# A change to a kernel

A Trainium2 kernel in raw Bass. Each change is traced through the code before it is run; then its result is given, and at the end why.

## The inputs

From the reference program:

~~~python
D_MODEL = 1024
BATCH = 1
SEQ = 256
DEPTH = 2
BRANCH_WIDTH = D_MODEL // 2
N_BRANCHES = 4
ATT_HEADS = 8
ATT_KV_HEADS = 2
ATT_HEAD_DIM = BRANCH_WIDTH // ATT_HEADS
ROT_DIM = ATT_HEAD_DIM // 4
ROPE_THETA = 500000.0
IDX_HEADS = 4
IDX_HEAD_DIM = 64
INDEX_TOPK = 256
Q_BLOCK = 128
RWKV_HEAD = 64
RWKV_HEADS = BRANCH_WIDTH // RWKV_HEAD
RWKV_DECAY_LORA = 32
RWKV_A_LORA = 32
RWKV_GATE_LORA = 96
RWKV_GN_EPS = 64e-5
POOL_WINDOWS = (2, 4, 8, 16)
POOL_GROUPS = len(POOL_WINDOWS)
POOL_GROUP_DIM = BRANCH_WIDTH // POOL_GROUPS
RET_HEADS = 8
RET_KEY_DIM = BRANCH_WIDTH // 2 // RET_HEADS
RET_VALUE_DIM = BRANCH_WIDTH // RET_HEADS
RET_CHUNK = 128
RET_THETA = 10000.0
RET_GN_EPS = 1e-6
D_FF = 4 * D_MODEL
NORM_EPS = 1e-5
A_COLS = (ATT_HEADS * ATT_HEAD_DIM, ATT_KV_HEADS * ATT_HEAD_DIM, ATT_KV_HEADS * ATT_HEAD_DIM,
          IDX_HEADS * IDX_HEAD_DIM, IDX_HEAD_DIM, IDX_HEADS)
C_COLS = (BRANCH_WIDTH,)
N_A = sum(A_COLS)
N_B = sum(B_COLS)
N_C = sum(C_COLS)
def setup_inputs(seed=0):
    out = dict(first_inputs(seed))
    for name, value in second_inputs(seed + 1).items():
        if name != "x":
            out[name + "_2"] = value
    return out
def setup_inputs(seed=0):
    import zlib
    import numpy as np
    out = dict(_drawn_inputs(seed))
    spreads = {}
    factors = {'rwkv_w2': 2.946,
     'rwkv_a0': 2.865,
     'rwkv_k_k': 2.706,
     'norm_mix_2': 6.007,
     'norm_ffn_2': 4.68,
     'gdn_a_log_2': 3.624,
     'gdn_o_norm_2': 8.0,
     'mla_q_norm_2': 8.0,
     'mla_kv_norm_2': 8.0,
     'final_norm_2': 2.958}
    for name, (base, spread) in spreads.items():
        noise = np.random.default_rng([zlib.crc32(name.encode()), seed]).standard_normal(out[name].shape)
        drawn = base * np.exp(spread * noise) if base else spread * noise
        out[name] = jnp.asarray(drawn.astype(out[name].dtype))
    for name, factor in factors.items():
        out[name] = (out[name] * factor).astype(out[name].dtype)
    return out
~~~

## The kernel

This version passes the check below. Parts that the changes do not touch are left out, as marked.

~~~python
from collections import defaultdict
from contextlib import ExitStack
from itertools import islice
import numpy as np
import concourse.bass as bass
from concourse import mybir
F32 = mybir.dt.float32
F32R = mybir.dt.float32r
U32 = mybir.dt.uint32
I32 = mybir.dt.int32
ALU = mybir.AluOpType
ACT = mybir.ActivationFunctionType
AX = mybir.AxisListType
P = 128
S = 256
TT = S // P
D = 1024
KD = D // P
DEPTH = 2
BW = 512
KB = BW // P
CH = 64
DFF = 4096
A0, B0, C0, D0, G0 = 0, 1092, 2788, 3300, 4836
TOPK = 64
RAW = 3
NEXP = 16384
NKEY = 128
PH, PK = 8, 16
EARLY, EARLY_ROUTER = 32, 24
STAGING, EARLY_SLOTS = 4, 3
# ... lines 32 to 38 stand in the diff
MOD_STEPS = FIRST_STEPS + MLP_STEPS
MOD_GROUPS = (((0, 0), (0, 1), (0, 4), (0, 5), (1, 0), (1, 1)), ((0, 2), (0, 3), (1, 2), (1, 3), (1, 4), (1, 5)))
BIG = 1e30
FILL = -1e38
TAKEN = -3e38
CONST_COLS = [("ident", 128), ("bones", 128), ("ones", 128), ("rot_att", 128), ("rot_ret", 128), ("rot_moba", 128),
              ("rot_mla", 128), ("mask_heads", 256), ("ident_heads", CH), ("lower_heads", CH), ("upper_in", 128), ("tri01", 128),
              ("tri_fill", 128), ("tri_bias", 128), ("causal_bias1", 256), ("heads_bias", CH),
              ("iota", 128), ("freq", 4), ("pool_first", 64)]
CONST_AT, _at = {}, 0
for _name, _n in CONST_COLS:
    CONST_AT[_name] = (_at, _n)
    _at += _n
NCONST = _at
def rotation(period, rot):
    m = np.zeros((P, P), np.float32)
    half = rot // 2
    for base in range(0, P, period):
        for i in range(half):
            m[base + half + i, base + i] = -1.0
            m[base + i, base + half + i] = 1.0
    return m
def constants():
    c = np.zeros((P, NCONST), np.float32)
    def put(name, a):
        at, n = CONST_AT[name]
        c[:, at:at + n] = a
    i = np.arange(P)
    same = (i[:, None] // CH) == (i[None, :] // CH)
    upper_in = (i[:, None] <= i[None, :]) & same
    lower_in = (i[:, None] >= i[None, :])
    put("ident", np.eye(P))
    put("bones", same)
    put("ones", 1.0)
    put("rot_att", rotation(64, 16))
    put("rot_ret", rotation(32, 32))
    put("rot_moba", rotation(128, 128))
    put("rot_mla", rotation(64, 64))
    row, col = i[:, None] % CH, np.arange(CH)[None, :]
    put("mask_heads", np.concatenate([-1.0 * (row < col), row <= col, row < col, row <= col], 1))
# ... lines 79 to 122 left out
        self.uses[name] += 1
        return self.uses[name] > buffers
    def freed(self, name, buffers):
        return self.uses[name] - buffers
def positive(n):
    return not isinstance(n, int) or n > 0
def two_stacks(nc, io, out):
    ctx = ExitStack()
    with ctx:
        sems = {}
        def sem(name):
            if name not in sems:
                sems[name] = ctx.enter_context(nc.semaphore(name))
            return sems[name]
        address = {}
        def sb(name, shape, dt=F32):
            t = ctx.enter_context(nc.sbuf_tensor(name, shape, dt))[(slice(None),) * len(shape)]
            address[name] = nc.sbuf_base - 4 * int(np.prod(shape[1:]))
            return t
        def rounded(name, over, first, shape):
            t = nc.alloc_sbuf_tensor_at(name, shape, F32R, offset=address[over] + 4 * first)
            return t[(slice(None),) * len(shape)]
        arena = sb("arena", [P, 32768])
        ring_all = sb("ring", [P, RING * 1024 + AHEAD])
        ring = ring_all[:, 0:RING * 1024].rearrange("p (b n) -> p b n", n=1024)
        xT = sb("xT", [P, KD, S])
        hT = sb("hT", [P, KD, S])
        cst = sb("cst", [P, NCONST])
        small = sb("small", [P, 128])
        cond = sb("cond", [P, 8])
        sb("before_less", [P, 16])
        less_plain = sb("less_plain", [P, P])
        mod = sb("mod", [P, DEPTH, MOD])
        tab = sb("tab", [P, 2, 2, S])
        wT = sb("wT", [P, 2, S])
        sb("before_selT", [P, 80])
        selT = sb("selT", [P, 4, S])
        uT_all = sb("uT", [P, 2048 + AHEAD])
        uT = uT_all[:, 0:2048].rearrange("p (a n) -> p a n", n=1024)
        vec = sb("vec", [P, 4, P])
# ... lines 163 to 169 stand in the diff
        less = rounded("less", "less_plain", 0, [P, P])
        h_low = rounded("h_low", "hT", 0, [P, KD, S])
        t_high, t_low = rounded("t_high", "hT", 0, [P, KD, S]), rounded("t_low", "ring", 6 * 1024 + AHEAD, [P, KD, S])
        PB = [ctx.enter_context(nc.psum_tensor(f"bank{i}", [P, 512], F32)) for i in range(8)]
        def C(name):
            at, n = CONST_AT[name]
            return cst[:, at:at + n]
        def area(at, *dims):
            n = int(np.prod(dims))
            v = arena[:, at:at + n]
            if len(dims) == 2:
                v = v.rearrange("p (a b) -> p a b", b=dims[1])
            if len(dims) == 3:
                v = v.rearrange("p (a b c) -> p a b c", b=dims[1], c=dims[2])
            if len(dims) == 4:
                v = v.rearrange("p (a b c d) -> p a b c d", b=dims[1], c=dims[2], d=dims[3])
            return v
        MU_ROWS = slice(VEC1["mu_r"][0], VEC1["mu_ga"][0] + 1)
        def keep_col(l, name, j):
            at = 48 + 16 * l + VEC1["mu_" + name][0] + j - VEC1["mu_r"][0]
            return small[:, at:at + 1]
        def vcol(tile, rows, name, j=0):
            return vec[:, tile, rows[name][0] + j:rows[name][0] + j + 1]
        G_ROWS, A_ROWS = slice(0, 96), slice(96, P)
        LORA = [(name, j) for j in range(4) for name in ("w2", "a2")] + [("g2", j) for j in range(4)]
        units = []
        tiles = {}
        stage_units = {}
        def unit_of(src, rows, k, n, dup=1):
            return [(rows, k, n * d, n, src, n * dup) for d in range(dup)]
        def tile(label, unit_list, n):
            tiles[label] = (len(tiles), len(units), len(unit_list), n)
            units.extend(unit_list)
        def columns(w, c0, n, dup=1):
            return unit_of(w[:, c0:c0 + n].rearrange("(k p) n -> p k n", p=P), P, w.shape[0] // P, n, dup)
        def parts(w, total, *spans):
            out, at = [], 0
            for c0, n in spans:
                out.append((P, KD, at, n, w[:, c0:c0 + n].rearrange("(k p) n -> p k n", p=P), total))
                at += n
# ... lines 210 to 410 left out
        ST = uT[:, 0, 0:256].rearrange("p (a b) -> p a b", b=CH)
        RHS = uT[:, 0, 512:768].rearrange("p (a b) -> p a b", b=CH)
        US = uT[:, 1, 0:256].rearrange("p (a b) -> p a b", b=CH)
        STMP = uT[:, 1, 512:768].rearrange("p (a b) -> p a b", b=CH)
# ... lines 415 to 422 left out
        res_s = area(12544 + BACK, 4, S)
        up_t = area(13568 + BACK, 32, S)
        rstd = selT[:, 0, :]
        HIGH = 4
        weight_high = rounded("weight_high", "arena", 21760, [P, HIGH, 1024])
        weight_low = rounded("weight_low", "ring", 0, [P, RING, 1024])
        hidden_high = rounded("hidden_high", "arena", 25856 + AHEAD, [P, KD, S])
        first_weight_high = rounded("first_weight_high", "arena", 0, [P, HIGH, 1024])
        first_high, first_low = rounded("first_high", "uT", AHEAD, [P, KD, S]), rounded("first_low", "arena", 30080 + AHEAD, [P, KD, S])
        second_low = rounded("second_low", "arena", 27904 + AHEAD, [P, KD, S])
        early_high, early_low = rounded("early_high", "arena", 21760, [P, EARLY_SLOTS, 1024]), rounded("early_low", "ring", 2 * 1024, [P, EARLY_SLOTS + 1, 1024])
        LOW_AT = (0, 1, 3)
        g_high, g_low = rounded("g_high", "ring", 6 * 1024 + AHEAD, [P, KD, S]), rounded("g_low", "hT", 0, [P, KD, S])
        gate_highs = [rounded("gate_high0", "arena", 2048, [P, 1024]), rounded("gate_high1", "arena", 7680, [P, 1024]),
                      rounded("gate_high2", "ring", 5 * 1024, [P, 1024])]
# ... lines 438 to 442 left out
        up_high = rounded("up_high", "arena", AHEAD, [P, 32, S])
        up_low = rounded("up_low", "arena", 13568 + BACK, [P, 32, S])
# ... lines 445 to 495 left out
        one_d = uT[:, 0, :].rearrange("p (b t e) -> p b t e", b=2, t=4)
        one_p = uT[:, 1, :].rearrange("p (b t e) -> p b t e", b=2, t=4)
# ... lines 498 to 621 left out
        mod_w = [area(W0 + 3904, 2, 1024), uT]
        mod_sum = [arena[:, at:at + 1024] for at in (W0 + 8608, W0 + 9632, *(8192 + AHEAD + 1024 * i for i in range(4)))]
# ... lines 624 to 664 left out
        def _(eng):
# ... lines 666 to 672 left out
            def stream(label, moving, tokens=False, width=S):
# ... lines 674 to 678 left out
                for u in range(count):
# ... lines 680 to 682 left out
                    if tokens:
                        for tt in range(TT):
                            for i in range(k):
                                ins = eng.matmul(ps[:, tt * P:tt * P + n], moving(i)[:, tt * P:tt * P + P], wv[:, i, :],
                                                 start=(i == 0), stop=(i == k - 1))
                    else:
                        for i in range(k):
                            ins = eng.matmul(ps[0:n, 0:width], wv[:, i, :], moving(u * 8 + i),
                                             start=(u == 0 and i == 0), stop=(u == count - 1 and i == k - 1))
                    ins.then_inc(sem("unit_done"), 1)
            def stream_split(label, high, low, ready=(None, None), unit_ready=None):
# ... lines 694 to 697 left out
                for u in range(count):
# ... lines 699 to 705 left out
                    for part, (w, x) in enumerate(((wl, high), (wh, low), (wh, high))):
                        for i in range(k):
                            if part < 2 and ready[part]:
                                eng.wait_ge(sem(ready[part]), pe.next(ready[part]))
                            ins = eng.matmul(PB[t % BANKS][:, 0:S], w[:, i, :], x[:, u * 8 + i, :],
                                             start=(u == 0 and part == 0 and i == 0),
                                             stop=(u == count - 1 and part == 2 and i == k - 1))
                    ins.then_inc(sem("unit_done"), 1)
            def stream_gate(label):
# ... lines 715 to 722 left out
                for part, (w, x) in enumerate(((wl, g_high), (wh, g_low), (wh, g_high))):
                    for i in range(KD):
                        if q % GATES == 0 and part == 0:
                            eng.wait_ge(sem("g_high"), pe.next("g_high"))
                        if q % GATES == 0 and part == 1 and i % 2 == 0:
                            eng.wait_ge(sem("g_low"), pe.next("g_low"))
                        ins = eng.matmul(PB[t % BANKS][:, 0:S], w[:, i, :], x[:, i, :], start=(part == 0 and i == 0),
                                         stop=(part == 2 and i == KD - 1))
# ... lines 731 to 1168 left out
            def early_turn(l, n, k):
                if k == 0:
                    eng.wait_ge(sem(f"u_full{n % 2}"), 16 * (n // 2 + 1) + U_SLOT * l)
                if k % 4 == 0 and n > EARLY_ROUTER:
                    eng.wait_ge(sem("uH_ready"), 2 * n - 1 + k // 4 + 2 * NKEY * l)
# ... lines 1174 to 1179 left out
            def early_rest(l, n):
                for q in range(2):
                    eng.wait_ge(sem("uH_ready"), 2 * n + q + 1 + 2 * NKEY * l)
                    eng.matmul(early_bank(n, q)[:, :], less, early_high[:, n % EARLY_SLOTS, q * 512:q * 512 + 512],
                               start=False, stop=True, skip_group_check=True).then_inc(sem("u_rest"), 1)
            def early_products(l, n):
# ... lines 1186 to 1189 left out
                products = [(part, moving, k) for part, moving in ((high, second_low), (high, hidden_high), (low, hidden_high))
                            for k in range(KD)]
                for i, (part, moving, k) in enumerate(products):
                    ins = eng.matmul(PB[6 + n % 2][:, 0:S], part[:, k * P:k * P + P], moving[:, k, :], start=(i == 0),
                                     stop=(i == len(products) - 1))
                ins.then_inc(sem("exp_mm"), 1)
            def early_score(l, n, k):
                if k == 0:
                    eng.wait_ge(sem("uH_ready"), 2 * n + 2 + 2 * NKEY * l)
                    if positive(n - 1 + NKEY * l):
                        eng.wait_ge(sem("gelu_done"), n - 1 + NKEY * l)
                ins = eng.matmul(PB[6 + n % 2][:, 0:S], early_uT(n, k, k + 1), hT[:, k, :], start=(k == 0), stop=(k == KD - 1))
                if k == KD - 1:
                    ins.then_inc(sem("exp_mm"), 1)
            def gate_matrices(l):
                base = 64 * l
                def group(n):
                    b = n % 2
                    eng.wait_ge(sem("one_rows"), n + (1 + base))
                    eng.wait_ge(sem("pool_rows"), n + (1 + base))
                    if n >= 2:
                        eng.wait_ge(sem("gate_ev"), n - 1 + base)
                    for j in range(4):
                        ins = eng.matmul(PB[b][:, j * P:j * P + P], one_p[:, b, j, :], one_d[:, b, j, :],
                                         start=True, stop=True)
                    ins.then_inc(sem("gate_mm"), 1)
                for n in range(EARLY_ROUTER, EARLY):
                    for k in range(KD):
                        group(8 * (n - EARLY_ROUTER) + k)
                        early_score(l, n, k)
                        if n + 1 < EARLY:
                            early_turn(l, n + 1, k)
            def expert_tiles(l):
                base, fbase, lbase = NKEY * l, NKEY * l + EARLY, FULL * l
                def score(i, f):
                    b = f % 2
                    eng.wait_ge(sem("uH_ready"), i * 12 + (2 * f + 2 + 2 * fbase))
                    if positive(i * 6 + (f + fbase - 1)):
                        eng.wait_ge(sem("gelu_done"), i * 6 + (f + fbase - 1))
                    products = [(part, moving, k) for part, moving in ((0, t_high), (0, t_low), (1, t_high)) for k in range(KD)]
                    for n, (part, moving, k) in enumerate(products):
                        if part == 1 and k % 4 == 0:
# ... lines 1232 to 1238 stand in the diff
                    b = j % 2
                    if first:
                        eng.wait_ge(sem("gate_ev"), 64 * (l + 1))
                    for q in range(2):
                        chunks = [(c, slice(c * P, c * P + P)) for c in range(4 * q, 4 * q + 4)]
                        eng.wait_ge(sem("wH_ready"), i * 8 + (j + 1 + base))
                        eng.wait_ge(sem("vH_ready"), i * 16 + (2 * j + q + 1 + 2 * base))
                        for c, d in chunks:
                            eng.matmul(expert_sum(c), v_high[:, d], w_high[:, b, :], start=first and c % 2 == 0, stop=False,
                                       skip_group_check=True)
                        eng.wait_ge(sem("wL_ready"), i * 8 + (j + 1 + base))
                        for c, d in chunks:
                            eng.matmul(expert_sum(c), v_high[:, d], w_low[:, b, :], start=False, stop=False, skip_group_check=True)
                        eng.wait_ge(sem("vL_ready"), i * 16 + (2 * j + q + 1 + 2 * base))
                        for c, d in chunks:
                            ins = eng.matmul(expert_sum(c), v_low[:, j % 4, d], w_high[:, b, :], start=False,
                                             stop=last and c % 2 == 1, skip_group_check=True)
                        ins.then_inc(sem("v_free"), 1)
                def eight(i):
                    for j in range(8):
                        if j in FULL_AT:
                            score(i, FULL_AT[j])
                        if j or not isinstance(i, int) or i:
                            combine(i, j - 1, first=isinstance(i, int) and i == 0 and j == 1)
                eight(0)
                with eng.Fori(1, 15) as i:
                    eight(i)
                eight(15)
                combine(15, 7, last=True)
            def gdn(l, fill):
                def projects(n):
                    for label in islice(fill, n):
                        project(label)
                eng.wait_ge(sem("gdn_sq"), pe.next("gdn_sq"))
                for j in range(8):
                    ins = eng.matmul(PB[4 + j // 2][:, (j % 2) * S:(j % 2) * S + S], C("ones"), gsq[:, j, :],
                                     start=True, stop=True)
                ins.then_inc(sem("gdn_products"), 1)
                projects(sum(GDN_SUMS))
                eng.wait_ge(sem("gdn_tensor_in"), pe.next("gdn_tensor_in"))
# ... lines 1279 to 1492 left out
        def _(eng):
            act = Counts()
            copied = [0]
            def evac(label, dest, func=ACT.Copy, **kw):
# ... lines 1497 to 1517 left out
            def indexer_keys(label):
# ... lines 1519 to 1521 left out
                eng.activation(ki_t[0:CH, 0, :], ps[0:CH, 0:S], ACT.Copy)
                eng.activation(ki_t[CH:P, 0, :], ps[0:CH, 0:S], ACT.Copy)
                eng.activation(wi_rows[CH:CH + 4, :], ps[CH:CH + 4, 0:S], ACT.Copy).then_inc(sem("evac"), 1)
            def raw_of(k, raw, gains):
                eng.activation(raw[:, k, 0:S], xT[:, k, :], ACT.Copy, scale=gains[:, k:k + 1]).then_inc(sem("raw_ready"), 1)
# ... lines 1527 to 1551 left out
            def projected(label):
# ... lines 1553 to 1556 left out
                elif label[0] == "pool":
                    evac(label, oC[:, label[2], :], ACT.Copy, scale=vcol(label[1], VEC1, "pool_scale", label[2]))
# ... lines 1559 to 1571 left out
                elif label[0][0] == "s":
                    kind, l, j = label
                    evac(label, place_of(label), ACT.Copy, scale=keep_col(l, kind[1:], j)[0:tiles[label][3]])
                else:
                    evac(label, place_of(label), ACT.Silu if label[0] in ("rg", "z") else ACT.Copy)
            def gate_rounded(l, q):
                if q < GATES:
# ... lines 1579 to 1582 left out
                    eng.activation(gate_high(q), ring[:, slot_of[n], :], ACT.Copy).then_inc(sem("gate_high"), 1)
            def gates_ahead(l, j):
                if j == 3:
                    eng.wait_ge(sem("unit_done"), tiles["rv", l, 0][1])
                if 3 <= j < 3 + KD:
                    eng.activation(g_high[:, j - 3, :], hT[:, j - 3, :], ACT.Copy).then_inc(sem("g_high"), 1)
# ... lines 1589 to 1592 left out
            def attention_parts(jobs, moba=False):
# ... lines 1594 to 1598 left out
                def columns(j):
# ... lines 1600 to 1603 left out
                    eng.activation(probsT[:, j % 2, 0:job["ns"]], turn_bank(j, moba)[:, 0:job["ns"]],
                                   ACT.Copy).then_inc(sem("pT_ready"), 1)
                def outputs(j):
                    job = jobs[j]
                    eng.wait_ge(sem("pv_mm"), act.next("pv_mm"))
                    eng.activation(job["dest"], turn_bank(j, moba)[job["rows"], 256:384],
                                   ACT.Copy).then_inc(sem("pv_out"), 1)
# ... lines 1611 to 1625 left out
            def head_inverse(turned, fill):
                for k in range(6):
                    for g in range(2):
                        eng.wait_ge(sem("sq_mm"), act.next("sq_mm"))
                        if k < 5:
                            eng.activation(turned[:, 4 * g:4 * g + 4, :].rearrange("p a b -> p (a b)"), PB[5 + 2 * g][:, 0:S],
                                           ACT.Copy).then_inc(sem("sq_by_scalar"), 1)
# ... lines 1633 to 1665 left out
            def retention(l, fill):
                for pair in range(4):
                    projected(next(fill))
                    eng.wait_ge(sem("ret_out_mm"), act.next("ret_out_mm", 2))
                    eng.activation(oD[:, pair, :], PB[4 + pair % 2][:, 0:S], ACT.Copy).then_inc(sem("ret_out_ev"), 1)
                group_roots(islice(fill, FILL_NORM))
            def rwkv(l, fill):
                for half in range(2):
                    for label in islice(fill, FILL_PLACED[half]):
                        projected(label)
                    for u in range(4):
                        eng.wait_ge(sem("block_mm"), act.next("block_mm"))
                        eng.activation(TOK[:, 2 * u:2 * u + 2, :, :].rearrange("p a b c -> p (a b c)"),
                                       PB[5 + 2 * (u % 2)][:, 0:6 * CH], ACT.Copy).then_inc(sem("tok_ev"), 1)
                    head_inverse(HT, fill)
                    for c in range(2):
# ... lines 1682 to 1684 left out
                        eng.activation(US.rearrange("p a b -> p (a b)"), PB[5][:, 0:S], ACT.Copy).then_inc(sem("u_ev"), 1)
# ... lines 1686 to 1689 left out
                        eng.activation(YT[:, :, t0:t0 + CH], PB[6][:, 0:S].rearrange("p (a b) -> p a b", b=CH),
                                       ACT.Copy).then_inc(sem("y_ev"), 1)
                group_roots(fill)
            def rounded_hidden(norm, high):
                for k in range(KD):
                    eng.wait_ge(sem("h_ready"), KD * norm + k + 1)
                    eng.activation(high[:, k, :], hT[:, k, :], ACT.Copy).then_inc(sem("hidden_high"), 1)
            high_made = [0]
            def weights_high(label, ahead=HIGH - 1):
                end = min(split_end(label) + ahead, split_end(last_in_parts(label)))
                for q in range(high_made[0], end):
# ... lines 1701 to 1705 left out
                    eng.activation(high_of(n)[:, 0:size], ring[:, slot_of[n], 0:size],
                                   ACT.Copy).then_inc(sem("weight_high"), 1)
# ... lines 1708 to 1726 left out
            def gdn(fill):
# ... lines 1728 to 1772 left out
                for b in range(8):
                    eng.wait_ge(sem("uw_mm"), act.next("uw_mm"))
                    eng.activation(uw_t[:, b, :], PB[4 + b % 4][:, 0:S], ACT.Copy).then_inc(sem("uw_ev"), 1)
                exps, columns, outputs = attention_parts(moba_jobs(), moba=True)
                for c in range(4):
# ... lines 1778 to 1783 left out
                    ins = eng.activation(mix_t[:, 0:4, CH * c:CH * c + CH],
                                         PB[5][:, 0:S].rearrange("p (a b) -> p a b", b=CH), ACT.Copy)
# ... lines 1786 to 1804 left out
            def experts(l):
# ... lines 1806 to 1813 left out
                for tt in range(TT):
                    for b in range(4):
                        eng.wait_ge(sem("key_mm"), act.next("key_mm"))
                        eng.activation(key_t[:, tt, 4 * b:4 * b + 4, :].rearrange("p a b -> p (a b)"), PB[4 + b][:, :],
                                       ACT.Copy).then_inc(sem("key_ev"), 1)
# ... lines 1819 to 1834 left out
                for i in range(3):
                    ins = eng.activation(selT[:, i, :], PB[i][:, 0:S], ACT.Copy)
                ins.then_inc(sem("pickT_ev"), 1)
            def early_high_part(l, n):
                for q in range(2):
# ... lines 1840 to 1842 left out
                    eng.activation(early_high[:, n % EARLY_SLOTS, q * 512:q * 512 + 512], early_bank(n, q)[:, :],
                                   ACT.Copy).then_inc(sem("uH_ready"), 1)
            def early_low_part(l, n):
                for q in range(2):
                    eng.wait_ge(sem("u_rest"), 2 * n + q + 1 + 2 * EARLY_ROUTER * l)
                    eng.activation(early_low[:, LOW_AT[n % EARLY_SLOTS], q * 512:q * 512 + 512], early_bank(n, q)[:, :],
                                   ACT.Copy).then_inc(sem("early_low"), 1)
            def early_columns(l, n, q):
                eng.wait_ge(sem("u_turned"), 2 * n + q + 1 + 2 * NKEY * l)
                if n < EARLY_ROUTER + 2:
                    eng.wait_ge(sem("exp_mm"), EARLY_ROUTER - EARLY_SLOTS + 2 * (n - EARLY_ROUTER) + 1 + NKEY * l)
                else:
                    eng.wait_ge(sem("exp_mm"), n - 1 + NKEY * l)
                eng.activation(early_uT(n, 4 * q, 4 * q + 4), PB[4 + q][:, :], ACT.Copy).then_inc(sem("uH_ready"), 1)
            def early_gelu(l, n):
                eng.wait_ge(sem("exp_mm"), n + 1 + NKEY * l)
                if n >= STAGING:
                    eng.wait_ge(sem(f"e_stored{n % STAGING}"), 16 * (n // STAGING + EARLY // STAGING * l))
                eng.activation(staging(n), PB[6 + n % 2][:, 0:S], ACT.Gelu).then_inc(sem("gelu_done"), 1)
            def gate_matrices(l):
                base = 64 * l
                for n in range(EARLY_ROUTER, EARLY):
                    for k in range(KD):
                        g = 8 * (n - EARLY_ROUTER) + k
                        eng.wait_ge(sem("gate_mm"), g + (1 + base))
                        if g == 63:
                            u_high(l, 0, 0, 1)
                        eng.activation(arena[:, g * 512:g * 512 + 512], PB[g % 2][:, :], ACT.Copy).then_inc(sem("gate_ev"), 1)
                        if k % 4 == 3 and n + 1 < EARLY:
                            early_columns(l, n + 1, k // 4)
                        if n == EARLY - 1 and k in (2, 4, 6):
                            turned_high(l, k // 2 - 1)
                        if g == 62:
                            u_high(l, 0, 0, 0)
                    if n + 1 < EARLY:
                        early_gelu(l, n)
            def turned_high(l, n):
                eng.wait_ge(sem("h_turned"), 256 * (l + 1))
                eng.activation(hidden_part(t_high, n), hidden_part(h_turned, n), ACT.Copy).then_inc(sem("hH_ready"), 1)
# ... lines 1882 to 1888 stand in the diff
                    eng.wait_ge(sem(f"v_full{j % 4}"), i * 32 + (16 * (j // 4 + 1) + 512 * l))
                    for q in range(2):
                        d = slice(q * 512, q * 512 + 512)
                        if positive(i * 16 + (2 * j + q - 1 + 2 * base)):
                            eng.wait_ge(sem("v_free"), i * 16 + (2 * j + q - 1 + 2 * base))
                        eng.activation(v_high[:, d], ring[:, 2 + j % 4, d], ACT.Copy).then_inc(sem("vH_ready"), 1)
                def activate(i, j):
                    b = j % 2
                    if j in FULL_AT:
                        eng.wait_ge(sem("exp_mm"), i * 6 + (FULL_AT[j] + 1 + fbase))
                    if positive(i * 16 + (2 * j - 2 + 2 * base)):
                        eng.wait_ge(sem("v_free"), i * 16 + (2 * j - 2 + 2 * base))
                    if j in FULL_AT:
                        eng.activation(gelu[:, b, :], PB[6 + FULL_AT[j] % 2][:, 0:S], ACT.Gelu).then_inc(sem("gelu_done"), 1)
                    eng.wait_ge(sem("weighed"), i * 8 + (j + 1 + base))
                    eng.activation(w_high[:, b, :], gelu[:, b, :], ACT.Copy).then_inc(sem("wH_ready"), 1)
                    if not (isinstance(i, int) and i == 0 and j == 0):
                        values_high(i, j)
                def eight(i):
                    for j in range(8):
                        if j + 1 in FULL_AT and not (isinstance(i, int) and i == 0 and j == 0):
                            eng.wait_ge(sem("exp_mm"), i * 6 + (FULL_AT[j + 1] + fbase))
                            for q in range(2):
                                u_high(l, i, FULL_AT[j + 1], q)
                        activate(i, j)
                eng.wait_ge(sem("exp_mm"), NKEY * l + EARLY)
                turned_high(l, H_PARTS - 1)
                early_gelu(l, EARLY - 1)
                eng.wait_ge(sem("one_rows"), 64 * (l + 1))
                eng.wait_ge(sem("pool_rows"), 64 * (l + 1))
                values_high(0, 0)
                eight(0)
                with eng.Fori(1, 15) as i:
                    eight(i)
                eight(15)
            eng.wait_ge(sem("rows_zero"), 1)
            layer_rows(eng, 1)
            for b in range(4):
                eng.wait_ge(sem("x_ready"), act.next("x_ready"))
                eng.activation(square[:, 2 * b:2 * b + 2, :], xT[:, 2 * b:2 * b + 2, :], ACT.Square).then_inc(sem("sq_ready"), 2)
            eng.wait_ge(sem("x_turned"), 5)
            eng.activation(vec[:, :, :].rearrange("p a b -> p (a b)"), PB[6][:, :], ACT.Copy).then_inc(sem("vec_ready"), 1)
            eng.activation(less, C("ident"), ACT.Copy, scale=-1.0)
            for l in range(DEPTH):
# ... lines 1933 to 1964 left out
                for j in range(DFF // P):
# ... lines 1966 to 1975 left out
                    eng.activation(up_high[:, j, :], up_t[:, j, :], ACT.Copy).then_inc(sem("up_high"), 1)
# ... lines 1977 to 2016 left out
            for q in range(2):
                eng.wait_ge(sem("out_mm"), act.next("out_mm"))
                eng.activation(out_t[:, 0, q * 512:q * 512 + 512], PB[q][:, :], ACT.Copy).then_inc(sem("out_ready"), 1)
        @block.gpsimd
        def _(eng):
# ... lines 2022 to 2054 left out
            def means(l):
                n = S + 16
                for g in range(4):
# ... lines 2058 to 2068 left out
                    tt_(pooled[:, g, :], pooled[:, g, :], x, ALU.subtract).then_inc(sem("pool_step"), 1)
# ... lines 2070 to 2073 left out
                    ins = tt_(pooled[:, g, 0:16], pooled[:, g, 0:16], x[:, 0:16], ALU.subtract)
# ... lines 2075 to 2077 left out
            def gate_rows(l):
                base = 64 * l
                eng.wait_ge(sem("pickT_ev"), l + 1)
                for n in range(64):
                    b = n % 2
                    if n >= 2:
                        eng.wait_ge(sem("pool_rows"), n - 1 + base)
                        eng.wait_ge(sem("gate_mm"), n - 1 + base)
# ... lines 2086 to 2090 left out
            for l in range(DEPTH):
# ... lines 2092 to 2101 left out
                for n in range(H_PARTS):
                    eng.wait_ge(sem("g_high"), KD * l + 2 * n + 2)
                    tt_(hidden_part(g_low, n), hidden_part(hT, n), hidden_part(g_high, n).bitcast(F32),
                        ALU.subtract).then_inc(sem("g_low"), 1)
# ... lines 2106 to 2242 left out
        def _(eng):
# ... lines 2244 to 2426 left out
            def gate_rest(l, q):
                n = gate_units[GATES * l + q]
                eng.wait_ge(sem("gate_high"), GATES * l + q + 1)
                tt_(weight_low[:, slot_of[n], :], ring[:, slot_of[n], :], gate_high(q).bitcast(F32),
                    ALU.subtract).then_inc(sem("gate_low"), 1)
# ... lines 2432 to 2498 left out
            def rwkv_prep(l):
# ... lines 2500 to 2525 left out
                tt_(EX, RL, LD, ALU.subtract).then_inc(sem("act_in"), 1)
                eng.wait_ge(sem("act_in"), dve.next("act_in"))
                copied_out(("a2", l, 3))
                for j in range(4):
                    ins = ts_(LD[:, j, :], RA[:, j, :], 1.0, vcol(l, VEC1, "rwkv_k_a", j), ALU.subtract, ALU.mult)
# ... lines 2531 to 2547 left out
            def rwkv(l):
# ... lines 2549 to 2552 left out
                for half in range(2):
                    def part(x):
# ... lines 2555 to 2557 left out
                    tt_(place(KR[:, :, 0, :]), part(KK), part(EX), ALU.mult)
                    tt_(place(KR[:, :, 1, :]), part(r_s), part(EP), ALU.mult)
                    gate_rest(l, (5, 13)[half])
                    tt_(place(BM), part(RA), part(EN), ALU.mult)
                    tt_(place(KM), part(k_s), part(EN), ALU.mult).then_inc(sem("blocks_ready"), 1)
# ... lines 2563 to 2626 left out
            def mod_reduced(l, g):
                layer, at = MOD_GROUPS[l][g]
                start = VEC2[f"mod_b{layer}"][0] + KD * at
                part = mod[:, layer, KD * at:KD * at + KD]
                eng.wait_ge(sem("mod_turned"), dve.next("mod_turned"))
                for b in range(2):
                    ins = eng.reduce_sum(part[:, 4 * b:4 * b + 4], PB[6 + b][:, :].rearrange("p (a b) -> p a b", b=P), axis=AX.X)
                ins.then_inc(sem("mod_read"), 1)
                eng.wait_ge(sem("mod_read"), dve.next("mod_read"))
                tt_(part, part, vec[:, 2, start:start + KD], ALU.add).then_inc(sem("dve_step"), 1)
# ... lines 2637 to 2646 left out
            def weights_low(label, ahead=HIGH - 2):
                end = min(split_end(label) + ahead, split_end(last_in_parts(label)))
                for q in range(low_made[0], end):
                    n = split_units[q]
                    eng.wait_ge(sem("weight_high"), q + 1)
                    tt_(weight_low[:, slot_of[n], :], ring[:, slot_of[n], :], high_of(n).bitcast(F32),
                        ALU.subtract).then_inc(sem("weight_low"), 1)
# ... lines 2654 to 2660 left out
            def split_hidden(high=hidden_high, low=h_low):
                for k in range(KD):
                    eng.wait_ge(sem("hidden_high"), dve.next("hidden_high"))
                    tt_(low[:, k, :], hT[:, k, :], high[:, k, :].bitcast(F32), ALU.subtract).then_inc(sem("hidden_split"), 1)
# ... lines 2665 to 2691 left out
            def gdn():
# ... lines 2693 to 2741 left out
                tt_(eg_t[:, 1, :, :], gl_t[:, :, 4:8], gl_t[:, :, 0:4], ALU.subtract).then_inc(sem("act_in"), 1)
# ... lines 2743 to 2748 left out
                tt_(dmat.rearrange("p (h t) n -> p h t n", t=TT), PB[5][:, :].rearrange("p (h t n) -> p h t n", t=TT, n=CH),
                    gl_t[:, :, 0:4].rearrange("p t h -> p h t").unsqueeze(3).to_broadcast([P, 4, TT, CH]),
                    ALU.subtract).then_inc(sem("dve_step"), 1)
                eng.wait_ge(sem("dve_step"), dve.next("dve_step"))
                tt_(dmat, dmat, C("heads_bias").unsqueeze(1).to_broadcast([P, 8, CH]), ALU.subtract).then_inc(sem("act_in"), 1)
# ... lines 2754 to 2785 left out
                for c in range(4):
# ... lines 2787 to 2789 left out
                    tt_(vn_t[r], u, PB[4][r, :].rearrange("p (a b) -> p a b", b=P), ALU.subtract).then_inc(sem("gv_ev"), 1)
# ... lines 2791 to 2843 left out
            def logits(t):
# ... lines 2845 to 2847 left out
                tt_(cv[:, t, :, :], cv[:, t, :, :], esum[:, 0, t, :].unsqueeze(2).to_broadcast([P, 8, 16]),
                    ALU.subtract).then_inc(sem(done), 1)
# ... lines 2850 to 2877 left out
                    eng.tensor_copy(first_k, ci_row)
                    eng.tensor_copy(second, ci).then_inc(sem("dve_step"), 1)
                    eng.wait_ge(sem("dve_step"), dve.next("dve_step"))
                    for i, pos in enumerate((first_k, second)):
                        spots = hot.rearrange("p h (a b) -> p h a b", b=16)
                        tt_(hot.rearrange("p h (a b) -> p (h a) b", b=16),
                            pos.rearrange("p h a -> p (h a)").unsqueeze(2).to_broadcast([P, 128, 16]),
                            C("iota")[:, 0:16].unsqueeze(1).to_broadcast([P, 128, 16]), ALU.is_equal).then_inc(sem("dve_step"), 1)
                        eng.wait_ge(sem("dve_step"), dve.next("dve_step"))
                        tt_(spots, spots, half[1][:, :, i, :].unsqueeze(2).to_broadcast([P, 8, 16, 16]),
                            ALU.mult).then_inc(sem("dve_step"), 1)
                        eng.wait_ge(sem("dve_step"), dve.next("dve_step"))
                        done = "picked" if t == TT - 1 and i == 1 else "dve_step"
                        eng.reduce_sum(pick_t[:, i, t, :], hot.rearrange("p h (a b) -> p (h a) b", b=16), axis=AX.X).then_inc(sem(done), 1)
                        eng.wait_ge(sem(done), dve.next(done))
                        if t == TT - 1 and i == 0:
                            shares()
            def gate_rows(l):
                base = 64 * l
                eng.wait_ge(sem("pickT_ev"), dve.next("pickT_ev"))
                for n in range(64):
                    b, two = n % 2, slice(n * 4, n * 4 + 2)
                    if n >= 2:
                        eng.wait_ge(sem("one_rows"), n - 1 + base)
                        eng.wait_ge(sem("gate_mm"), n - 1 + base)
                    tt_(one_p[:, b, 0:2, :], C("iota").unsqueeze(1).to_broadcast([P, 2, NKEY]),
                        selT[:, 1, two].unsqueeze(2).to_broadcast([P, 2, NKEY]), ALU.is_equal)
                    for j in range(4):
                        at = slice(n * 4 + j, n * 4 + j + 1)
                        ins = ts_(one_d[:, b, j, :], C("iota"), selT[:, 0, at], selT[:, 2, at], ALU.is_equal, ALU.mult)
                    ins.then_inc(sem("one_rows"), 1)
            def expert_tiles(l):
                base, fbase = NKEY * l, NKEY * l + EARLY
                def turn(i, f):
                    eng.wait_ge(sem(f"u_full{f % 2}"), i * (3 * FULL_LOAD) + (FULL_LOAD * (f // 2 + 1) + 16 * (EARLY // 2) + U_SLOT * l))
                    for q in range(2):
                        eng.transpose(PB[4 + q][:, :].rearrange("p (k e j) -> p k e j", e=QUADS, j=32),
                                      blocks_of(f, q)).then_inc(sem("u_turned"), 1)
                def u_low(i, f):
# ... lines 2917 to 2923 stand in the diff
                    col = slice(e, e + 1) if isinstance(e, int) else bass.ds(e, 1)
                    w = gelu[:, b, :]
                    if j in FULL_AT:
                        eng.wait_ge(sem("gelu_done"), i * 6 + (FULL_AT[j] + 1 + fbase))
                        active = w
                    else:
                        eng.wait_ge(sem("early_full"), i * 32 + (16 * (j // 4 + 1) + 512 * l))
                        if positive(i * 16 + (2 * j - 2 + 2 * base)):
                            eng.wait_ge(sem("v_free"), i * 16 + (2 * j - 2 + 2 * base))
                        active = early_g
                    tt_(w.unsqueeze(2), active.unsqueeze(2), gates[:, :, col], ALU.mult).then_inc(sem("weighed"), 1)
                    eng.wait_ge(sem("wH_ready"), i * 8 + (j + 1 + base))
                    tt_(w_low[:, b, :], w, w_high[:, b, :].bitcast(F32), ALU.subtract).then_inc(sem("wL_ready"), 1)
                    for q in range(2):
                        d = slice(q * 512, q * 512 + 512)
                        eng.wait_ge(sem("vH_ready"), i * 16 + (2 * j + q + 1 + 2 * base))
                        tt_(v_low[:, j % 4, d], ring[:, 2 + j % 4, d], v_high[:, d].bitcast(F32), ALU.subtract).then_inc(sem("vL_ready"), 1)
                def eight(i):
                    for j in range(8):
                        f = FULL_AT.get(j + 1)
                        if f is not None and not (isinstance(i, int) and i == 0 and f == 0):
                            u_low(i, f)
                        weigh(i, j)
                        if f is not None and not (isinstance(i, int) and i == 15 and f == 5):
                            turn(i, f + 1)
                eng.wait_ge(sem("uH_ready"), 2 * (base + EARLY))
                turn(0, 0)
                u_low(0, 0)
                for n in range(H_PARTS):
                    eng.wait_ge(sem("hH_ready"), H_PARTS * l + n + 1)
                    tt_(hidden_part(t_low, n), hidden_part(h_turned, n), hidden_part(t_high, n).bitcast(F32),
                        ALU.subtract).then_inc(sem("h_split"), 1)
                eng.wait_ge(sem("gate_ev"), 64 * (l + 1))
                eight(0)
                with eng.Fori(1, 15) as i:
                    eight(i)
                eight(15)
                if l == 0:
                    gains(1, 0, raw_c)
                for k in range(KD):
                    if k % 4 == 0:
                        eng.wait_ge(sem("v_free"), 2 * (base + NKEY) - 1 + k // 4)
                    stt_(xT[:, k, :], expert_sum(k), mod[:, l, 40 + k:41 + k],
                         xT[:, k, :], ALU.mult, ALU.add).then_inc(sem("x_ready"), 1)
                eng.wait_ge(sem("x_ready"), dve.next("x_ready", KD))
            eng.memset(rows_in, 0.0).then_inc(sem("rows_zero"), 1)
            eng.wait_ge(sem("rows_zero"), dve.next("rows_zero"))
            eng.memset(small[:, :], 0.0)
            for b in range(4):
                eng.wait_ge(sem("x_turned"), b + 1)
                eng.tensor_copy(xT[:, 2 * b:2 * b + 2, :].rearrange("p a b -> p (a b)"), PB[b][:, :]).then_inc(sem("x_ready"), 1)
            eng.wait_ge(sem("x_ready"), dve.next("x_ready", 4))
            for l in range(DEPTH):
                inv_norm(D, 1e-5)
                if l == 0:
                    eng.wait_ge(sem("vec_ready"), 1)
                    ts_(small[:, 48:80].rearrange("p (a b) -> p a b", b=16)[:, :, 0:14], vec[:, 0:2, MU_ROWS], -1.0, 1.0,
                        ALU.mult, ALU.add).then_inc(sem("dve_step"), 1)
                    eng.wait_ge(sem("dve_step"), dve.next("dve_step"))
                scaled(hT, vec[:, l, 0:8], "h_ready")
                if l == 1:
                    mod_reduced(0, 5)
                if l == 0:
                    eng.wait_ge(sem("tables_in"), 16 * 3)
                    eng.tensor_copy(wT[:, :, :], ipos).then_inc(sem("dve_step"), 1)
                    eng.wait_ge(sem("dve_step"), dve.next("dve_step"))
                weights_low(("sk", l, 0), 1)
                split_hidden(first_high, first_low)
                for label in first_tiles(l):
                    if in_parts(label):
# ... lines 2994 to 3015 left out
                for j in range(DFF // P):
# ... lines 3017 to 3024 left out
                    tt_(up_low[:, j, :], up_t[:, j, :], up_high[:, j, :].bitcast(F32), ALU.subtract).then_inc(sem("up_split"), 1)
# ... lines 3026 to 3093 left out
~~~

## The check

Each version is built for the chip and then run in the instruction-level simulator with its race detector on. The run must end, and the outputs must be finite and agree with the reference within bounds. A version can fail by a data race, a semaphore race, a deadlock, NaN or inf, wrong values, a read of memory that it has not written, or a refusal by the build. The simulator fills memory that was never written with NaN and refuses most reads of bytes that still belong to an earlier tile.

## Change 1, to the kernel above

~~~diff
--- before.py
+++ after.py
@@ -32,7 +32,7 @@
 FULL_AT = {1: 0, 2: 1, 3: 2, 5: 3, 6: 4, 7: 5}
 FULL = 96
 RING, NARROW = 8, 5
-AHEAD, BACK = 48, -80
+AHEAD, BACK, ASIDE = 48, -80, 32
 BANKS = 3
 MOD = 6 * KD
 FIRST_STEPS, MLP_STEPS = 16, 32
@@ -163,7 +163,7 @@
         early_g = vec[:, 0:2, :].rearrange("p a b -> p (a b)")
         gelu = tab[:, 0, :, :]
         w_high, w_low = rounded("w_high", "wT", 0, [P, 2, S]), rounded("w_low", "tab", 0, [P, 2, S])
-        u_parts = rounded("u_parts", "uT", 0, [P, 2, 1024])
+        u_parts = [rounded("u_rounded", "uT", 0, [P, 1024]), rounded("u_rest", "uT", 1024 + ASIDE, [P, 1024])]
         v_high = rounded("v_high", "selT", 0, [P, 1024])
         v_low = rounded("v_low", "ring", 2 * 1024, [P, 4, 1024])
         h_turned = ring_all[:, 6 * 1024 + AHEAD:8 * 1024 + AHEAD].rearrange("p (k s) -> p k s", s=S)
@@ -1232,7 +1232,7 @@
                             eng.wait_ge(sem("uL_ready"), i * 12 + (2 * f + 1 + k // 4 + 2 * lbase))
                         if isinstance(i, int) and i == 0 and f == 0 and n < 2 * KD and k % 2 == 0:
                             eng.wait_ge(sem("h_split" if moving is t_low else "hH_ready"), H_PARTS * l + k // 2 + 1)
-                        ins = eng.matmul(PB[6 + b][:, 0:S], u_parts[:, part, k * P:k * P + P], moving[:, k, :],
+                        ins = eng.matmul(PB[6 + b][:, 0:S], u_parts[part][:, k * P:k * P + P], moving[:, k, :],
                                          start=(n == 0), stop=(n == len(products) - 1))
                     ins.then_inc(sem("exp_mm"), 1)
                 def combine(i, j, first=False, last=False):
@@ -1882,7 +1882,7 @@
             def u_high(l, i, f, q):
                 d = slice(q * 512, q * 512 + 512)
                 eng.wait_ge(sem("u_turned"), i * 12 + (2 * f + 2 * (NKEY * l + EARLY) + q + 1))
-                eng.activation(u_parts[:, 0, d], PB[4 + q][:, :], ACT.Copy).then_inc(sem("uH_ready"), 1)
+                eng.activation(u_parts[0][:, d], PB[4 + q][:, :], ACT.Copy).then_inc(sem("uH_ready"), 1)
             def expert_tiles(l):
                 base, fbase = NKEY * l, NKEY * l + EARLY
                 def values_high(i, j):
@@ -2917,7 +2917,7 @@
                     for q in range(2):
                         d = slice(q * 512, q * 512 + 512)
                         eng.wait_ge(sem("uH_ready"), i * 12 + (2 * f + 2 * fbase + q + 1))
-                        tt_(u_parts[:, 1, d], PB[4 + q][:, :], u_parts[:, 0, d].bitcast(F32), ALU.subtract).then_inc(sem("uL_ready"), 1)
+                        tt_(u_parts[1][:, d], PB[4 + q][:, :], u_parts[0][:, d].bitcast(F32), ALU.subtract).then_inc(sem("uL_ready"), 1)
                 def weigh(i, j):
                     b = j % 2
                     e = i * 8 + j
~~~

### Trace

1. Hunks in order.
   - Constants: `ASIDE = 32` is new; `AHEAD` stays 48 and `BACK` stays -80.
   - Allocation: `u_parts` goes from one `[P, 2, 1024]` view over `uT` at 0 to a list. `u_rounded` sits at float 0 and `u_rest` at 1024 + 32 = 1056, both `[P, 1024]` F32R.
   - PE `score`: reads `u_parts[part][:, k * P:k * P + P]` into bank 6+b.
   - ACT `u_high`: writes `u_parts[0][:, d]` from banks 4 and 5, then increments `uH_ready`.
   - DVE `u_low`: writes `u_parts[1][:, d]`, then increments `uL_ready`.
   - No wait or increment changes.

2. Bounds and names. `uT_all` is `[P, 2048 + AHEAD]`, 2096 floats. `u_rest` covers 1056..2079, so it fits. The start shift is 128 bytes, a multiple of 4, as the Trainium skill's SBUF page requires of a 4-byte operand. `u_rest` is also a semaphore name (`.then_inc(sem("u_rest"), 1)`). The kernel already pairs `rounded("g_high", ...)` with `sem("g_high")`, and `weight_high` likewise, so the two kinds of name coexist. Nothing grows in SBUF.

3. Who else holds these floats? `one_p = uT[:, 1, :]` split as `(b t e)`, b=2, t=4, e=128. So `one_p[:, 0]` is 1024..1535 and `one_p[:, 1]` is 1536..2047.
   - Before the change, `u_low` q=0 wrote 1024..1535, exactly the b=0 half, and q=1 wrote the b=1 half.
   - Now q=0 writes 1056..1567, which takes in 1536..1567: `one_p[:, 1, 0, 0:32]`. q=1 writes 1568..2079.

4. Is the last reader of `one_p[:, 1]` done when q=0 is written? That reader is PE `group(63)`, b = 63 % 2 = 1: `eng.matmul(PB[b][:, j * P:j * P + P], one_p[:, b, j, :], one_d[:, b, j, :], ...)`, whose j=0 matmul reads 1536..1663. Its completion takes `gate_mm` to 64 + base.

5. What does DVE wait for before that write? Take l=0: base=0, fbase=32. In `expert_tiles` it waits `uH_ready` ≥ 64, runs `turn(0, 0)`, then `u_low(0, 0)`. There q=0 waits `uH_ready` ≥ 2*32 + 0 + 1 = 65. The early phase supplies 2 * 32 = 64 increments, so the 65th comes from `u_high(l, 0, 0, 0)`.

6. When does ACT issue it? In `gate_matrices`, under `if g == 62: u_high(l, 0, 0, 0)`. The last `gate_mm` wait before it is `g + (1 + base)` = 63, which proves groups 0..62 complete. The wait for 64 comes only at g=63, ahead of `u_high(l, 0, 0, 1)`. So count 65 implies `gate_mm` 63 and nothing about group 63. For the old layout that was exact: q=0 touched only the b=0 half, last read by group 62.

7. Could another edge order group 63 before the DVE write?
   - DVE `gate_rows` at n=63 waits `gate_mm` ≥ 62, which is earlier.
   - `turn(0, 0)` waits `u_full0`, a load count. The loads' own waits are in lines left out, so no order is read from them; no printed line ties that load to group 63.
   - `u_high` q=0 waits `u_turned` ≥ 65, which DVE's own transpose supplies.
   - `turned_high` waits `h_turned`; its producer is left out.
   - `eng.wait_ge(sem("gate_ev"), 64 * (l + 1))` would close the question, but on DVE it stands after `u_low(0, 0)`.
   - On PE, group 63 waits `one_rows` 64, `pool_rows` 64 and `gate_ev` 62; none waits for or precedes the u_low write. PE issues `early_score(l, 31, 6)` between groups 62 and 63, so group 63 can be in flight while ACT handles g=62.
   The suspicion therefore stands: the read of 1536..1567 by PE and the DVE write there are unordered in both layers. The architecture page of the Trainium skill says engines run in parallel and synchronise only through semaphores.

8. Is q=1 safe? It waits `uH_ready` ≥ 66, which follows ACT's `gate_mm` 64 wait. Group 63 is done by then.

9. Steady state, i=1, f=0: `u_low` q=0 waits for count 12 + 64 + 1 = 77, from a `u_high` that waits `exp_mm` ≥ 6 + 0 + 32 = 38, all earlier scores. The reads of `u_rest` by score 37 are finished. In `score`, part 1 with k=0 and k=4 waits `uL_ready` for each half, and k*P stays within that half. The last trip, i=15, f=5, has the same form.

10. The tail 2048..2079: the printed overlapping view is `first_high` at 48..2095, written at a layer's start. Both layers' copies follow `h_ready` and come before any `u_low` write of the experts. PE has issued and completed its reads of `first_high` before those writes. Ordered.

11. Weighing: the only fault found is the 32-float overlap of the first `u_low` half with `one_p[:, 1, 0, 0:32]`, still being read by group 63. The matmul may often finish first in time, leaving the values right, but no semaphore carries that order and the race detector is on. The forecast is a data race in layer 0, at the move from gate matrices to expert tiles.

Verdict before the run: it fails with a data race (chance of passing: 6 in 100).

### Result

The version failed with a data race.

~~~text
RaceCondition: Single-core race (core 0)
WRITE(u_rest_52) without proper synchronization with prior op READ(uT) which is PE instruction #10286, but this WRITE is only synchronized with PE instructions through #10284.
Prior Instruction I-12362 :  PE Matmult wait:S[gate_ev]>=62 out=[dt.float32@bank1_set:[[512, 128], [1, 128]]] in=[dt.float32@uT_set+512:[[2096, 128], [1, 128]], dt.float32@uT_set+1536:[[2096, 128], [1, 128]]] start_tensor_calc=True stop_tensor_calc=True tile_size=(128, 128) tile_position=(0, 0) 
Current Instruction I-30108 : DVE TensorTensor wait:S[uH_ready]>=65 out=[dt.float32r@u_rest_52_set:[[1024, 128], [1, 512]]] in=[dt.float32@bank4_set:[[512, 128], [1, 512]], dt.float32@u_rounded_51_set:[[1024, 128], [1, 512]]] op=AluOpType.subtract  update:S[uL_ready]++1
Prior Instruction Traceback:
  File
~~~

## Trying a fix

Steps 4 to 7 found it: PE #10286, which waits `gate_ev` >= 62 and reads `uT` from 1536, is group 63's first matmul; the DVE write of `u_rest_52` waits only `uH_ready` >= 65. DVE needs `gate_mm` 64 per layer; one wait there keeps `ASIDE`.

~~~diff
--- before.py
+++ after.py
@@ -2949,4 +2949,5 @@
                 eng.wait_ge(sem("uH_ready"), 2 * (base + EARLY))
                 turn(0, 0)
+                eng.wait_ge(sem("gate_mm"), 64 * (l + 1))
                 u_low(0, 0)
                 for n in range(H_PARTS):
~~~

The wait orders all four matmuls of group 63 before the first `u_low` write. Group 63 needs `one_rows`, `pool_rows` and `gate_ev` 62, and ACT's `u_high` at g=62 needs DVE's `turn(0, 0)`; all of DVE's share precedes the wait, so no cycle appears. Layer 1's `gate_mm` increments follow later DVE rows, so the count is safe. The remaining risk is a user of floats 2048 to 2079 in left-out lines, which seems small. Chance of passing: 90 in 100.

The patched version passed the check.

The pass confirms that the added wait gives the order the check missed. It cures the fault and keeps the whole change; the patched version was not run on a chip. DVE gives up overlapping its first `u_low` half with group 63. Moving `u_high(l, 0, 0, 0)` from `g == 62` to `g == 63`, behind ACT's `gate_mm` wait and ahead of `u_high(l, 0, 0, 1)`, is another place, untested.

## Why change 1 failed

The deciding rule, from the Trainium skill's architecture page, is that engines are ordered only by semaphores. Before the change, the first half-write ended at 1535, inside the half that group 62 read last, so the existing waits sufficed. A chip could be harmed (not run): group 63 also waits for `pool_rows` and may start late, reading overwritten gate rows.

The trace in hindsight. The forecast of the trace was right. Steps 3 and 6 decided it.

One phrase in step 7 is false when read of the increments that make up the counts: of `one_rows` 64, `pool_rows` 64 and `gate_ev` 62 it says "none waits for or precedes the u_low write". DVE issues the 64th `one_rows` increment before `u_low`, and ACT's 62nd `gate_ev` precedes the `u_high` at g=62. Both bound group 63's start, not its end, so the finding holds.

Step 7 left the `u_full0` and `h_turned` chains open, their producers being left out; the result settles that neither orders the pair in layer 0. Its "both layers" was shown by no failing run for layer 1; the patched version waits in both.

To carry over. When a view over a reused buffer is shifted, recompute which part each half-write now covers, and check that its waits, directly or through another engine's waits, order it after the last reader of every part touched, not only of the part it used to match.
